# A change to a kernel

A Trainium2 kernel in raw Bass. Each change is traced through the code before it is run; then its result is given, and at the end why.

## The inputs

From the reference program:

~~~python
D_MODEL = 1024
BATCH = 1
SEQ = 512
DEPTH = 1
CHUNK = 64
Q_BLOCK = 128
HEAD_DIM = 64
N_RET_HEADS = 8
N_FOX_HEADS = 8
RET_WIDTH = N_RET_HEADS * HEAD_DIM
FOX_WIDTH = N_FOX_HEADS * HEAD_DIM
MIX_WIDTH = RET_WIDTH + FOX_WIDTH
N_MEM = 256
N_XATTN_HEADS = 4
XATTN_HEAD_DIM = D_MODEL // N_XATTN_HEADS
D_FF = -(-8 * D_MODEL // (3 * 256)) * 256
ROPE_BASE = 10000.0
EPS = 1e-6
NEG_INF = -1e30
IN_SIZES = (RET_WIDTH, RET_WIDTH, RET_WIDTH, RET_WIDTH, FOX_WIDTH, FOX_WIDTH, FOX_WIDTH, N_FOX_HEADS)
IN_WIDTH = sum(IN_SIZES)
MIX_WIDTH_2 = D_MODEL
ATT_WIDTH = MIX_WIDTH_2 // 2
POOL_WIDTH = MIX_WIDTH_2 - ATT_WIDTH
N_Q_HEADS = ATT_WIDTH // HEAD_DIM
N_KV_HEADS = 2
Q_PER_KV = N_Q_HEADS // N_KV_HEADS
KV_WIDTH = N_KV_HEADS * HEAD_DIM
GRID_W = 64
AXIS_ROPE_DIM = HEAD_DIM // 2
ROPE_THETA = 10000.0
POOL_WINDOWS = (2, 4, 8, 16)
N_POOL_GROUPS = len(POOL_WINDOWS)
POOL_GROUP_DIM = POOL_WIDTH // N_POOL_GROUPS
D_FF_2 = 2816
CONV_W = 3
N_MOD = 6
def setup_inputs(seed=0):
    out = dict(first_inputs(seed))
    for name, value in second_inputs(seed + 1).items():
        if name != "x":
            out[name + "_2"] = value
    return out
def setup_inputs(seed=0):
    import zlib
    import numpy as np
    out = dict(_drawn_inputs(seed))
    spreads = {}
    factors = {'g_mix': 2.838,
     'g_ret_out': 6.593,
     'g_fox_q': 8.0,
     'g_fox_k': 8.0,
     'g_xattn': 8.0,
     'g_mem': 8.0,
     'g_xq': 8.0,
     'g_xk': 8.0,
     'g_ffn': 4.169,
     'b_ada_2': 6.301,
     'norm1_g_2': 8.0,
     'q_norm_g_2': 29.671,
     'k_norm_g_2': 27.635,
     'pool_scale_2': 4.209,
     'norm2_g_2': 23.591,
     'conv_b_2': 51.153}
    for name, (base, spread) in spreads.items():
        noise = np.random.default_rng([zlib.crc32(name.encode()), seed]).standard_normal(out[name].shape)
        drawn = base * np.exp(spread * noise) if base else spread * noise
        out[name] = __import__('jax').numpy.asarray(drawn.astype(out[name].dtype))
    for name, factor in factors.items():
        out[name] = (out[name] * factor).astype(out[name].dtype)
    return out
~~~

## The kernel

This version passes the check below. Parts that the changes do not touch are left out, as marked.

~~~python
from contextlib import ExitStack
import numpy as np
import concourse.bass as bass
from concourse import mybir
F32 = mybir.dt.float32
F32R = mybir.dt.float32r
ALU = mybir.AluOpType
ACT = mybir.ActivationFunctionType
AX = mybir.AxisListType
P = 128
T = 512
D = 1024
KT = D // P
TT = T // P
COLS = 256
HEAD = 64
# ... lines 17 to 30 left out
PAD = 8
PADDED = T + 2 * PAD
STREAM = [("mix_fm", 10), ("mix_tm", 4), ("memk", 4), ("memv", 4), ("out", 4), ("xq", 4), ("xo", 4),
          ("ffn", FT), ("down", 12), ("in2", 6), ("out2", 4), ("ffn2", FT), ("down2", 12)]
PAIRS = [("mix_fm", 10), ("mix_tm", 4), ("memk", 4), ("memv", 4), ("out", 4), ("xq", 4), ("xo", 4),
# ... lines 36 to 44 left out
SLAB0 = firsts(STREAM)
PAIR0 = firsts(PAIRS)
# ... lines 47 to 51 left out
C_EPS, C_EPS64, C_ONE, C_MEAN_D, C_MEAN_X, C_HALF = range(6)
def build(nc, w_slabs, x_t, mem_t, par_d, con_d, wff_d, rope1_d, rope2_d, decay_d, sel_d, rcnt_d, ada_d, out_t):
    with ExitStack() as ctx:
        at = [-(-nc.sbuf_base // 64) * 64]
        def sb(name, shape, dt=F32, offset=None):
            size = 4 * int(np.prod(shape[1:]))
            if offset is None:
                offset = at[0]
                at[0] += -(-size // 64) * 64
            return nc.alloc_sbuf_tensor_at(name, shape, dt, offset=offset)
# ... lines 62 to 66 left out
        xh = sb("xh", [P, KT, T], F32R)
        xl_at = at[0]
        xl = sb("xl", [P, KT, T], F32R)
        ret_raw = sb("ret_raw", [P, 4, T], offset=xl_at)
        raw = [sb(f"raw{i}", [P, KT, COLS]) for i in range(2)]
        whi = [sb(f"whi{i}", [P, KT, COLS], F32R) for i in range(2)]
        wlo = [sb(f"wlo{i}", [P, KT, COLS], F32R) for i in range(2)]
# ... lines 74 to 78 left out
        warm = sb("warm", [P, 1])
# ... lines 80 to 84 left out
        tail = at[0]
        def rg_sb(name, shape, kib, dt=F32):
            return sb(name, shape, dt, offset=region + int(kib * 1024))
# ... lines 88 to 119 left out
        fl = rg_sb("fl", [P, FT, T], 44, F32R)
        adar = [sb(f"adar{i}", [P, KT, P], offset=tail + 4096 * i) for i in range(2)]
        adacc = [sb(f"adacc{i}", [P, P], offset=tail + 8192 + 512 * i) for i in range(2)]
        assert tail + 8192 + 1024 <= nc.sbuf_usable_end, (tail + 9216, nc.sbuf_usable_end)
        q2 = rg_sb("q2", [P, 4, T], 0)
        k2 = rg_sb("k2", [P, T], 8)
        v2 = rg_sb("v2", [P, TT, P], 10)
# ... lines 127 to 135 stand in the diff
        k2l = rg_sb("k2l", [P, T], 14, F32R)
        v_fm = rg_sb("v_fm", [P, T], 58)
# ... lines 138 to 143 stand in the diff
        def ccol(i, n=1):
            return con[:, CONSTS["cols"] + i:CONSTS["cols"] + i + n]
        def ring(step, name):
            c = 8 * (step % 4) + 2 * ("max", "bias", "sum", "inverse").index(name)
            return small[:, c:c + 2]
        q_scale, eps_rows, mem_scale, token_root = small[:, 32:64], small[:, 48:52], small[:, 52:54], small[:, 56:60]
        def pcol(name, i=0):
            return par[:, PARAMS[name] + i:PARAMS[name] + i + 1]
        def f(a):
            return a.bitcast(F32)
# ... lines 154 to 157 left out
        wlo_ready = sem("wlo_ready")
        slab_done = sem("slab_done")
        pair_free = sem("pair_free")
# ... lines 161 to 171 left out
        tables_in = sem("tables_in")
# ... lines 173 to 181 left out
        ATT = "scores negmax exp norm tp pt pv hi lo"
        fox = sems("fox", ATT)
        xat = sems("xat", ATT)
        gqa = sems("gqa", ATT)
        xkn = sems("xkn", "sq stat var sd out vsd vscale")
        xqn = sems("xqn", "sq stat var sd")
        qkn = sems("qkn", "sq cp stat sd k out hi lo")
# ... lines 189 to 194 left out
        def _(sp):
# ... lines 196 to 207 left out
            sp.dma_start(wff[:, :, :], wff_d).then_inc(wff_in, 16)
            for u in range(1, 4):
                load_x(u)
            for s in range(2):
                sp.dma_start(raw[s][:, :, :], w_slabs[s]).then_inc(raw_in[s], 16)
            sp.dma_start(rope1[:, :, :], rope1_d).then_inc(mix_tables_in, 16)
            sp.dma_start(sel[:, :], sel_d).then_inc(mix_tables_in, 16)
            for i in range(2):
                sp.dma_start(decay[i][:, :, :], decay_d[i]).then_inc(decay_in[i], 16)
            load_pairs(1, SLAB0["memk"] // 2 + 1)
            for c in range(2, RET_HEADS // 2):
                sp.wait_ge(ret["mul"], 2 * TT * (c - 1))
                sp.dma_start(decay[c % 2][:, :, :], decay_d[c]).then_inc(decay_in[c % 2], 16)
            sp.wait_ge(ret["pv"], RET_HEADS // 2)
            sp.dma_start(memx[:, :, :], mem_t.rearrange("(k p) m -> p k m", p=P)).then_inc(mem_in, 16)
            load_pairs(SLAB0["memk"] // 2 + 1, SLAB0["ffn"] // 2 + 2)
            def load_ada(j, s):
                sp.dma_start(adar[s][:, :, :], ada_d[j]).then_inc(ada_in[s], 16)
            for j in range(2):
                load_ada(j, j)
            with sp.Fori(0, FT // 2) as i:
                for q in range(4):
                    s = q % 2
                    sp.wait_ge(ada["acc"], i * 4 + (q + 1))
                    sp.dma_start(adar[s][:, :, :], ada_d[bass.ds(i * 4 + (q + 2), 1)].rearrange(
                        "o p k n -> (o p) k n")).then_inc(ada_in[s], 16)
                for s in range(2):
                    g = SLAB0["ffn"] + 4 + s
                    sp.wait_ge(wlo_ready, i * 2 + (g - 1))
                    sp.dma_start(raw[s][:, :, :], w_slabs[bass.ds(i * 2 + g, 1)].rearrange(
                        "o p k n -> (o p) k n")).then_inc(raw_in[s], 16)
            first = SLAB0["ffn"] // 2 + 2 + FT // 2
            load_pairs(first, first + 1)
            for j in range(2 * FT + 2, MODS):
                sp.wait_ge(ada["acc"], j - 1)
                load_ada(j, j % 2)
# ... lines 244 to 250 stand in the diff
                sp.wait_ge(pair_free, PAIR0["down2"] + m + 3)
                sp.dma_start(out_v[:, 2 * m:2 * m + 2, :], h[:, 2 * m:2 * m + 2, :]).then_inc(out_done, 16)
            sp.wait_ge(out_done, 4 * 16)
        @block.gpsimd
        def _(pool_e):
            with pool_e.Fori(0, SLABS // 2) as i:
                for s in range(2):
                    pool_e.wait_ge(whi_ready, i * 2 + (s + 1))
                    nc.gpsimd.tensor_tensor(wlo[s][:, :, :], raw[s][:, :, :], f(whi[s][:, :, :]),
                                            ALU.subtract).then_inc(wlo_ready, 1)
        @block.scalar
        def _(act):
            seq = [0]
            def link(ins):
                seq[0] += 1
                ins.then_inc(act_step, 1)
                act.wait_ge(act_step, seq[0])
            def make_hi(g):
                if g >= SLABS:
                    return
                act.wait_ge(raw_in[g % 2], 16 * (g // 2 + 1))
                if g >= 2:
                    act.wait_ge(slab_done, g - 1)
                nc.scalar.activation(whi[g % 2][:, :, :], raw[g % 2][:, :, :], ACT.Copy).then_inc(whi_ready, 1)
            def finish_norm(n, hi, shift, beside):
                act.wait_ge(n["sum"], 1)
                nc.scalar.activation(token_root, att[0][:, 0:TT], ACT.Sqrt, bias=ccol(C_EPS)).then_inc(n["sd"], 1)
# ... lines 278 to 315 left out
            for u in range(4):
                act.wait_ge(slab_done, u + 1)
                for j in range(2):
# ... lines 319 to 322 left out
                    for r in range(4):
                        last = nc.scalar.activation(tmp[t % 2][32 * r:32 * r + 32, :],
# ... lines 325 to 328 left out
            for u in range(4, 8):
# ... lines 330 to 333 left out
                for j in range(2):
                    t = 2 * (u - 4) + j
                    b = lin[2 * (u % 2) + j]
                    dst = (qf if t < 4 else kf)[:, t % 4, :]
                    nc.scalar.activation(squares[t // 4][:, t % 4, :], b[:, :], ACT.Square).then_inc(foxn["sq"], 1)
                    last = nc.scalar.activation(dst, b[:, :], ACT.Copy)
# ... lines 340 to 358 left out
            for u in range(10, 14):
                act.wait_ge(slab_done, u + 1)
                v = vr if u < 12 else vf
                for j in range(2):
                    c0 = (u % 2) * COLS
                    for a in range(2):
                        t = 2 * j + a
                        last = nc.scalar.activation(v[:, t, c0:c0 + COLS], lin[2 * (u % 2) + j][:, a * COLS:(a + 1) * COLS],
# ... lines 367 to 383 left out
            def softmax_act(a, steps, group, tbank, width, blocks, scaled, out, hi_out, extra=None):
                for j in range(steps + 2):
# ... lines 386 to 395 left out
                    if j < steps:
                        act.wait_ge(a["negmax"], j + 1)
                        for e in range(2):
                            n, w = 2 * j + e, width(j)
                            nc.scalar.activation(expd[n % 4][:, 0:w], att[n % 4][:, 0:w], ACT.Exp,
                                                 bias=ring(j, "bias" if scaled else "max")[:, e:e + 1],
                                                 scale=q_scale[:, n:n + 1] if scaled else 1.0,
                                                 accum_out=ring(j, "sum")[:, e:e + 1]).then_inc(a["exp"], 1)
# ... lines 404 to 407 left out
            def fox_hi(c):
                nc.scalar.activation(xh[:, 4 + c, :], lin[2 + c % 2][:, :], ACT.Copy).then_inc(fox["hi"], 1)
            def beside_fox_act(j):
# ... lines 411 to 416 left out
                if 9 <= j < 13:
                    for k in range(2 * (j - 9), 2 * (j - 9) + 2):
                        nc.scalar.activation(memh[:, k, :], memx[:, k, :], ACT.Copy, scale=pcol("g_mem", k)
# ... lines 420 to 426 left out
                    gn_square(u)
                if 0 <= u - 2 < 4:
                    gn_hi(u - 2)
            act.wait_ge(norms["mem"]["sum"], 1)
            nc.scalar.activation(mem_scale, att[1][:, M:M + 2], ACT.Sqrt, bias=ccol(C_EPS)).then_inc(xkn["vsd"], 1)
            for u in range(4):
# ... lines 433 to 445 stand in the diff
            for u in range(4):
# ... lines 447 to 457 stand in the diff
                act.wait_ge(xkn["var"], hd + 1)
                nc.scalar.activation(tmp[hd][:, 0:M], tmp[hd][:, 0:M], ACT.Sqrt).then_inc(xkn["sd"], 1)
            def residual_act(name, n, slabs_per_pair=1, split=None):
                def ahead(u, s):
                    make_hi(SLAB0[name] + u * slabs_per_pair + s + 2)
                if n is not None and split is None:
                    nc.scalar.activation(warm[:, :], ccol(C_ONE), ACT.Sqrt)
                for u in range(4):
                    for s in range(slabs_per_pair - (u == 3)):
                        ahead(u, s)
                    for j in range(2):
# ... lines 469 to 474 stand in the diff
                            act.wait_ge(pair_free, PAIR0[name] + u + 3)
                        if split is not None:
                            hi, gain = split
                            nc.scalar.activation(hi[:, k, :], h[:, k, :], ACT.Copy, scale=pcol(gain, k)).then_inc(n["hi"], 1)
# ... lines 479 to 485 stand in the diff
                g = SLAB0["xq"] + u
                p = PAIR0["xq"] + u
                act.wait_ge(slab_done, g + 1)
                for j in range(2):
                    t = 2 * u + j
                    b = lin[2 * (p % 2) + j]
                    nc.scalar.activation(squares[t // 4][:, t % 4, :], b[:, :], ACT.Square).then_inc(xqn["sq"], 1)
                    last = nc.scalar.activation(qx[:, t, :], b[:, :], ACT.Copy, scale=pcol("g_xq", j))
                last.then_inc(pair_free, 1)
                make_hi(g + 2)
            act.wait_ge(xqn["var"], 1)
            nc.scalar.activation(q_scale[:, 0:16], q_scale[:, 0:16], ACT.Sqrt, scale=float(M)).then_inc(xqn["sd"], 1)
            def xat_hi(hd):
                for j in range(2):
                    nc.scalar.activation(xah[:, 2 * hd + j, :], lin[2 + j][:, :], ACT.Copy).then_inc(xat["hi"], 1)
            softmax_act(xat, 8, 2, lin[0:2], lambda j: M, lambda j: 2, True,
                        lambda n: probt[0][:, 2 * (n // 4 % 2):2 * (n // 4 % 2) + 2, P * (n % 4):P * (n % 4 + 1)], xat_hi)
            residual_act("xo", norms["ffn"], split=(xh, "g_ffn"))
            act.wait_ge(norms["ffn"]["sum"], 1)
            nc.scalar.activation(rstd[:, :], att[0][:, :], ACT.Sqrt, bias=ccol(C_EPS)).then_inc(norms["ffn"]["sd"], 1)
            with act.Fori(0, FT // 2) as i:
                for s in range(2):
                    g = SLAB0["ffn"] + s
                    act.wait_ge(ffn["g"], i * 2 + (s + 1))
                    nc.scalar.activation(tmp[s][:, :], tmp[s][:, :], ACT.Silu).then_inc(ffn["act"], 1)
                    act.wait_ge(raw_in[s], i * 16 + 16 * (g // 2 + 2))
                    nc.scalar.activation(whi[s][:, :, :], raw[s][:, :, :], ACT.Copy).then_inc(whi_ready, 1)
                    act.wait_ge(ffn["y"], i * 2 + (s + 1))
                    nc.scalar.activation(fh[:, bass.ds(i * 2 + s, 1), :].rearrange("p o t -> p (o t)"),
# ... lines 515 to 536 stand in the diff
                        act.wait_ge(qkn["out"], t - 3)
# ... lines 538 to 578 stand in the diff
                        lambda n: probt[n % 2][:, :, P * (n // 2 % 4):P * (n // 2 % 4 + 1)], gqa_hi,
                        beside_gqa_act)
            residual_act("out2", norms["norm2"])
            finish_norm(norms["norm2"], xhi, 3 * KT, lambda: make_hi(SLAB0["ffn2"] + 1))
            with act.Fori(0, FT // 2) as i:
                for s in range(2):
                    g = SLAB0["ffn2"] + s
                    p = (PAIR0["ffn2"] + s) % 2
                    act.wait_ge(slab_done, i * 2 + (g + 1))
                    act.wait_ge(ffn2["pc"], i * 2 + (s + 1))
                    for j in range(2):
                        nc.scalar.activation(tmp[2 * s + j][:, :], lin[2 * p + j][:, :], ACT.Identity,
                                             scale=convp[s][:, 4 * j + 1:4 * j + 2], bias=convp[s][:, 4 * j + 3:4 * j + 4]
                                             ).then_inc(ffn2["cv"], 1)
                    act.wait_ge(raw_in[s], i * 16 + 16 * (g // 2 + 2))
                    nc.scalar.activation(whi[s][:, :, :], raw[s][:, :, :], ACT.Copy).then_inc(whi_ready, 1)
# ... lines 595 to 597 left out
                    nc.scalar.activation(fh[:, bass.ds(i * 2 + s, 1), :].rearrange("p o t -> p (o t)"),
                                         tmp[2 * s + 1][:, :], ACT.Copy).then_inc(ffn2["hi"], 1)
            residual_act("down2", None, 3)
        @block.vector
        def _(dve):
            seq = [0]
            def link(ins):
                seq[0] += 1
                ins.then_inc(dve_step, 1)
                dve.wait_ge(dve_step, seq[0])
            def accumulate(n, u, tiles=(0, 1), last=1):
                for j in tiles:
# ... lines 610 to 616 left out
                    ins = nc.vector.tensor_tensor(rstd[:, :], rstd[:, :], square[:, :], ALU.add)
# ... lines 618 to 653 left out
                    nc.vector.tensor_tensor(wffl[:, :, :], wff[:, :, :], f(wffh[:, :, :]), ALU.subtract).then_inc(ff["lo"], 1)
# ... lines 655 to 661 left out
            for j in range(2):
                ins = nc.vector.tensor_tensor(rope1[:, j, :], rope1[:, j, :], rstd[:, :], ALU.mult)
# ... lines 664 to 680 left out
            for u in range(4):
                for j in range(2):
                    t = 2 * u + j
                    dst = (qr if t < 4 else kr)[:, t % 4, :]
                    dve.wait_ge(rope["copy"], t + 1)
                    ins = nc.vector.tensor_tensor(dst, lin[2 * (u % 2) + j][:, :], rope1[:, 0, :], ALU.mult)
# ... lines 687 to 700 left out
            for t in range(8):
                dst = (qf if t < 4 else kf)[:, t % 4, :]
                sd = squares[t // 4][:, t % 4, :]
# ... lines 704 to 725 left out
                nc.vector.tensor_tensor(xl[:, c, :], tmp[c % 2][:, :], f(xh[:, c, :]), ALU.subtract).then_inc(ret["lo"], 1)
# ... lines 727 to 738 left out
            def softmax_dve(a, steps, group, width, scaled, lo_out, extra=None):
                for j in range(steps + 2):
                    if j < steps:
                        for e in range(2):
                            n = 2 * j + e
                            dve.wait_ge(a["scores"], n + 1)
                            last = nc.vector.tensor_reduce(ring(j, "max")[:, e:e + 1], att[n % 4][:, 0:width(j)], AX.X,
                                                           ALU.max, negate=True)
                        if scaled:
                            link(last)
                            last = nc.vector.tensor_tensor(ring(j, "bias"), ring(j, "max"), q_scale[:, 2 * j:2 * j + 2], ALU.mult)
# ... lines 750 to 802 left out
            def residual(name, n, scale=None, slabs_per_pair=1, split=None, beside=None):
# ... lines 804 to 810 left out
                for u in range(4):
                    p = PAIR0[name] + u
                    for j in range(2):
# ... lines 814 to 819 left out
                        if scale is None:
                            ins = nc.vector.tensor_tensor(h[:, k, :], b[:, :], h[:, k, :], ALU.add)
                        else:
                            ins = nc.vector.scalar_tensor_tensor(h[:, k, :], b[:, :], scale(k), h[:, k, :], ALU.mult, ALU.add)
# ... lines 824 to 842 left out
            for t in range(TT):
                last = nc.vector.tensor_scalar(var[:, :, t], means[:, :, t], eps_rows[:, t:t + 1], None, ALU.add)
# ... lines 845 to 847 left out
            def xat_lo(hd):
                for j in range(2):
                    dve.wait_ge(xat["hi"], 2 * hd + j + 1)
                    last = nc.vector.tensor_tensor(xal[:, 2 * hd + j, :], lin[2 + j][:, :], f(xah[:, 2 * hd + j, :]), ALU.subtract)
# ... lines 852 to 856 left out
            def ada_step(wait_in, wait_mm, s, wait_step):
                wait_in()
                wait_mm()
                for k in range(KT):
                    if k == 0:
                        ins = nc.vector.tensor_scalar(adacc[s][:, :], adar[s][:, 0, :], cact[:, 0:1], None, ALU.mult)
                    else:
                        wait_step(k)
                        ins = nc.vector.scalar_tensor_tensor(adacc[s][:, :], adar[s][:, k, :], cact[:, k:k + 1],
                                                             adacc[s][:, :], ALU.mult, ALU.add)
                    ins.then_inc(ada["step"] if k < KT - 1 else ada["acc"], 1)
            with dve.Fori(0, FT // 2) as i:
                for s in range(2):
                    p = (PAIR0["ffn"] + s) % 2
                    dve.wait_ge(slab_done, i * 2 + (SLAB0["ffn"] + s + 1))
                    nc.vector.tensor_tensor(tmp[s][:, :], lin[2 * p][:, :], rstd[:, :], ALU.mult).then_inc(ffn["g"], 1)
                    nc.vector.tensor_tensor(tmp[2 + s][:, :], lin[2 * p + 1][:, :], rstd[:, :], ALU.mult).then_inc(pair_free, 1)
                    for q in range(2 * s, 2 * s + 2):
# ... lines 875 to 877 left out
                        if q == 2 * s:
                            dve.wait_ge(ffn["act"], i * 2 + (s + 1))
                            dve.wait_ge(pair_free, i * 2 + (PAIR0["ffn"] + s + 3))
                            nc.vector.tensor_tensor(tmp[2 + s][:, :], tmp[s][:, :], tmp[2 + s][:, :], ALU.mult).then_inc(ffn["y"], 1)
                    dve.wait_ge(ffn["hi"], i * 2 + (s + 1))
                    nc.vector.tensor_tensor(fl[:, bass.ds(i * 2 + s, 1), :].rearrange("p o t -> p (o t)"), tmp[2 + s][:, :],
                                            f(fh[:, bass.ds(i * 2 + s, 1), :].rearrange("p o t -> p (o t)")),
                                            ALU.subtract).then_inc(ffn["lo"], 1)
# ... lines 886 to 890 left out
            def modulation():
                dve.wait_ge(ada["mm"], MODS + 2)
                link(nc.vector.tensor_tensor(mod[:, :], att[3][:, 0:MODS], par[:, PARAMS["b_ada"]:PARAMS["b_ada"] + MODS], ALU.add))
                for base, g in ((1, "norm1"), (4, "norm2")):
                    m = mod[:, base * KT:(base + 1) * KT]
                    ins = nc.vector.scalar_tensor_tensor(m, m, 1.0, par[:, PARAMS[g]:PARAMS[g] + KT], ALU.add, ALU.mult)
                ins.then_inc(ada["mod"], 1)
                dve.wait_ge(ada["mod"], 1)
            last_steps(2 * FT)
            residual("down", norms["norm1"], slabs_per_pair=3,
                     beside=lambda u: {1: lambda: last_steps(2 * FT + 2), 2: modulation}.get(u, lambda: None)())
            finish_norm(norms["norm1"], lambda k: mod[:, KT + k:KT + k + 1], xhi, xlo, shift=0)
# ... lines 903 to 934 stand in the diff
                dve.wait_ge(qkn["cp"], t + 1)
                ins = nc.vector.scalar_tensor_tensor(dst, b[:, :], pcol(name), rope2[:, 0, :], ALU.mult, ALU.mult)
                if t in (0, 2, 4):
                    ins.then_inc(pair_free, 1)
                link(nc.vector.scalar_tensor_tensor(tmp[t % 4][:, :], tmp[t % 4][:, :], pcol(name + "_sw"), rope2[:, 1, :],
                                                    ALU.mult, ALU.mult))
                nc.vector.tensor_tensor(dst, dst, tmp[t % 4][:, :], ALU.add).then_inc(qkn["out"], 1)
                if t == 2:
# ... lines 943 to 970 stand in the diff
            softmax_dve(gqa, 16, 4, lambda j: T, True, gqa_lo, beside_gqa_dve)
            residual("out2", norms["norm2"], scale=lambda k: mod[:, 2 * KT + k:2 * KT + k + 1])
            finish_norm(norms["norm2"], lambda k: mod[:, 4 * KT + k:4 * KT + k + 1], xhi, xlo, shift=3 * KT)
            with dve.Fori(0, FT // 2) as i:
                for s in range(2):
                    p = (PAIR0["ffn2"] + s) % 2
# ... lines 977 to 980 left out
                    for j, (t, b) in enumerate(((tg, bg), (tv, bv))):
                        dve.wait_ge(ffn2["cv"], i * 4 + (2 * s + j + 1))
                        nc.vector.scalar_tensor_tensor(t[:, 1:T], b[:, 0:T - 1], convp[s][:, 4 * j:4 * j + 1], t[:, 1:T],
                                                       ALU.mult, ALU.add).then_inc(ffn2["tap"], 1)
                    dve.wait_ge(ffn2["tap"], i * 6 + (3 * s + 1))
                    nc.vector.scalar_tensor_tensor(tg[:, 0:T - 1], bg[:, 1:T], convp[s][:, 2:3], tg[:, 0:T - 1],
                                                   ALU.mult, ALU.add).then_inc(ffn2["tap"], 1)
                    dve.wait_ge(ffn2["tap"], i * 6 + (3 * s + 2))
                    nc.vector.scalar_tensor_tensor(tv[:, 0:T - 1], bv[:, 1:T], convp[s][:, 6:7], tv[:, 0:T - 1],
                                                   ALU.mult, ALU.add).then_inc(pair_free, 1)
                    dve.wait_ge(pair_free, i * 2 + (PAIR0["ffn2"] + s + 3))
# ... lines 992 to 995 left out
                    nc.vector.tensor_tensor(fl[:, bass.ds(i * 2 + s, 1), :].rearrange("p o t -> p (o t)"),
                                            tmp[2 * s + 1][:, :],
                                            f(fh[:, bass.ds(i * 2 + s, 1), :].rearrange("p o t -> p (o t)")),
                                            ALU.subtract).then_inc(ffn2["lo"], 1)
            residual("down2", None, scale=lambda k: mod[:, 5 * KT + k:5 * KT + k + 1], slabs_per_pair=3)
        @block.tensor
        def _(pe):
            def three(out, whi_, wlo_, xhi_, xlo_, first, last):
                nc.tensor.matmul(out, whi_, xhi_, start=first, stop=False)
                nc.tensor.matmul(out, whi_, xlo_, start=False, stop=False)
                return nc.tensor.matmul(out, wlo_, xhi_, start=False, stop=last)
# ... lines 1007 to 1026 left out
            def first_pair(name, ready=None, order=range(KT), between=None, **kw):
                g, p = SLAB0[name], PAIR0[name]
                for s in range(2):
                    pe.wait_ge(wlo_ready, g + s + 1)
                    pe.wait_ge(pair_free, p + s + 1)
                    if s == 1 and between is not None:
                        between()
                    slab_fm((g + s) % 2, p + s, ready=ready if s == 0 else None, order=order, **kw).then_inc(slab_done, 1)
# ... lines 1035 to 1113 left out
            def attention(a, steps, group, tbank, scores, blocks, values, free, between=None):
# ... lines 1115 to 1118 left out
                for j in range(steps + 2):
                    if j < steps:
# ... lines 1121 to 1123 left out
                        pair = [scores(n) for n in (2 * j, 2 * j + 1)]
                        for i, ops in enumerate(zip(*pair)):
                            for out, lhs, rhs in ops:
                                last = i == len(pair[0]) - 1
# ... lines 1128 to 1251 left out
                nc.tensor.matmul(att[3][:, col], adacc[s][:, :], ccol(C_ONE), start=True, stop=True).then_inc(ada["mm"], 1)
            nc.tensor.matmul(att[2][:, 0:1], ident, ccol(C_ONE), start=True, stop=True).then_inc(ada["mm"], 2)
# ... lines 1254 to 1265 left out
            def down(name, parts, beside=None):
                g, p = SLAB0[name], PAIR0[name]
                for m in range(4):
                    pe.wait_ge(pair_free, p + m + 1)
                    for c in range(3):
                        s = (3 * m + c) % 2
                        ks = range(8 * c, min(8 * c + 8, FT))
                        pe.wait_ge(wlo_ready, g + 3 * m + c + 1)
# ... lines 1274 to 1283 left out
                        mm.then_inc(slab_done, 1)
# ... lines 1285 to 1291 left out
            def head_stats(first):
                for c in range(first, first + 2):
                    pe.wait_ge(qkn["sq"], c + 2)
                    for t in range(TT):
                        col = 2 * (TT * c + t)
                        mm = nc.tensor.matmul(att[3][:, col:col + 2], squares[(c + 1) // 4][:, (c + 1) % 4, P * t:P * (t + 1)],
                                              ccol(C_HALF, 2), start=True, stop=True)
                mm.then_inc(qkn["stat"], 1)
            g, p = SLAB0["in2"], PAIR0["in2"]
            for u in range(5):
# ... lines 1302 to 1310 stand in the diff
                    for t in range(TT):
# ... lines 1312 to 1326 stand in the diff
                    pe.wait_ge(qkn["lo"], (3, 3, 4, 5)[c])
                if n == 2:
                    pe.wait_ge(qkn["sd"], 2)
                qh, ql = (q[r:r + HEAD, c, P * t:P * (t + 1)] for q in (q2h, q2l))
                kh, kl = k2h[r:r + HEAD, :], k2l[r:r + HEAD, :]
# ... lines 1332 to 1344 stand in the diff
                if k < 4:
                    pe.wait_ge(gqa["lo"], k + 1)
            first_pair("out2", ready=mixed, order=(4, 5, 6, 7, 0, 1, 2, 3), half=True)
            project("out2", slab_fm, first=2, half=True)
            token_norm(norms["norm2"])
            first_pair("ffn2", ready=lambda k: pe.wait_ge(norms["norm2"]["lo"], k + 1))
            project("ffn2", slab_fm, first=2)
            down("down2", ffn2)
def rope_rows(angle_rows):
    c, s = np.cos(angle_rows.astype(np.float64)), np.sin(angle_rows.astype(np.float64))
    out = np.zeros((P, 2, T), np.float32)
    out[:, 0] = np.concatenate([c, c, c, c])
    out[:, 1] = np.concatenate([-s, s, -s, s])
    return out
def constants():
    pos = np.arange(T, dtype=np.float32)
    inv = (10000.0 ** (-np.arange(0, HEAD, 2, dtype=np.float64) / HEAD)).astype(np.float32)
    rope1 = rope_rows(inv[:, None] * pos[None, :])
    axis = HEAD // 2
# ... lines 1364 to 1376 left out
    src, dst = np.arange(P)[:, None], np.arange(T)[None, :]
# ... lines 1378 to 1384 left out
    rcnt = np.broadcast_to((1.0 / cnt)[None], (P, 4, T))
# ... lines 1386 to 1388 left out
def slabs_of(inputs):
    def fm(w, cols):
        return w.reshape(-1, P, w.shape[1]).transpose(1, 0, 2)[:, :, cols]
    def run(w, lo, hi):
        return [fm(w, np.arange(c, c + COLS)) for c in range(lo, hi, COLS)]
    def paired(a, b):
        return [np.concatenate([fm(a, np.arange(j * P, (j + 1) * P)), fm(b, np.arange(j * P, (j + 1) * P))], axis=2)
                for j in range(FT)]
    def down(w):
        padded = np.concatenate([w, np.zeros((3 * KT * P - FF, D), w.dtype)])
        return [fm(padded[c * KT * P:(c + 1) * KT * P], np.arange(m * COLS, (m + 1) * COLS))
                for m in range(4) for c in range(3)]
    g = {n: np.asarray(inputs[n])[0] for n in inputs if n.startswith("w_")}
    w = g["w_in"]
    out = []
    for lo in (0, 512, 2048, 2560, 1536, 1024, 3072):
        out += run(w, lo, lo + 512)
    out += run(g["w_xkv"], 0, 2 * D) + run(g["w_out"], 0, D) + run(g["w_xq"], 0, D) + run(g["w_xo"], 0, D)
    out += paired(g["w_gate"], g["w_up"]) + down(g["w_down"])
    w = g["w_in_2"]
    q = np.concatenate([hd * HEAD + AXIAL for hd in GQA_ORDER])
    k = 512 + np.concatenate([hd * HEAD + AXIAL for hd in range(2)])
    out += run(w, 768, 1280) + [fm(w, np.concatenate([k, np.arange(640, 768)])), fm(w, q[:COLS]), fm(w, q[COLS:])]
    wp = np.zeros((P, KT, COLS), np.float32)
    wp[:, 0:4, 0:P] = g["w_pool_2"].transpose(1, 0, 2)
    out.append(wp)
    rows = np.concatenate([np.concatenate([np.arange(hd * HEAD, (hd + 1) * HEAD) for hd in GQA_ORDER]), np.arange(512, D)])
    out += run(g["w_out_2"][rows], 0, D)
    out += paired(g["w_up_2"][:, :FF], g["w_up_2"][:, FF:]) + down(g["w_down_2"])
    assert len(out) == SLABS
    return np.stack(out)
def params_of(inputs):
    a = {n: np.asarray(inputs[n]) for n in inputs}
# ... lines 1422 to 1460 left out
~~~

## The check

Each version is built for the chip and then run in the instruction-level simulator with its race detector on. The run must end, and the outputs must be finite and agree with the reference within bounds. A version can fail by a data race, a semaphore race, a deadlock, NaN or inf, wrong values, a read of memory that it has not written, or a refusal by the build. The simulator fills memory that was never written with NaN and refuses most reads of bytes that still belong to an earlier tile. The race detector takes semaphore waits and drains, with what follows from them, as order. Queue order serves between TensorE's matmuls and transposes, except in the row-tile case below; on another engine it does not order a compute instruction's write after an earlier compute instruction's read, whatever the distance. It also counts as data races, when nothing orders them, two engines on one PSUM bank and 32-partition quadrant, reads included; two matmuls from different row tiles of one tiling mode into one bank and quadrant; and two Pool instructions in which different Q7 cores both read or both write the same 16 partitions, the cores being counted from each operand's start partition. A wait on an engine's compute instruction covers its earlier compute instructions. Most reads of SBUF or PSUM bytes last written under another tensor's name are refused, padding included.

## Change 1, to the kernel above

~~~diff
--- before.py
+++ after.py
@@ -127,9 +127,9 @@
         upool = rg_sb("upool", [P, 4, PADDED], 12)
         poolh = rg_sb("poolh", [P, 4, T], 24, F32R)
         pooll = rg_sb("pooll", [P, 4, T], 32, F32R)
-        rcnt = rg_sb("rcnt", [P, 4, T], 40)
-        win = [rg_sb(f"win{i}", [P, PADDED], 48 + 3 * i) for i in range(2)]
-        pooled = [rg_sb(f"pooled{i}", [P, T], 54 + 2 * i) for i in range(2)]
+        rcnt = [rg_sb(f"rcnt{i}", [P, T], kib) for i, kib in enumerate((40, 42, 56, 20.5))]
+        win = [sb(f"win{i}", [P, PADDED], offset=tail + 4 * PADDED * i) for i in range(2)]
+        pooled = [sb(f"pooled{i}", [P, T], offset=tail + 4 * (2 * PADDED + T * i)) for i in range(2)]
         q2h = rg_sb("q2h", [P, 4, T], 40, F32R)
         q2l = rg_sb("q2l", [P, 4, T], 48, F32R)
         k2h = rg_sb("k2h", [P, T], 12, F32R)
@@ -138,6 +138,7 @@
         rope2 = rg_sb("rope2", [P, 2, T], 60)
         lin = [ctx.enter_context(nc.psum_tensor(f"lin{i}", [P, T], F32)) for i in range(4)]
         att = [ctx.enter_context(nc.psum_tensor(f"att{i}", [P, T], F32)) for i in range(4)]
+        pool_banks = [lin[2 * (PAIR0["pool"] % 2):][:2], att[0:2]]
         def cst(name):
             return con[:, CONSTS[name]:CONSTS[name] + P]
         ident, blk64, mean_d, mask = (cst(n) for n in ("ident", "blk64", "mean_d", "mask"))
@@ -244,7 +245,8 @@
             load_pairs(first + 1, SLAB0["in2"] // 2 + 1)
             sp.wait_ge(slab_done, SLAB0["in2"])
             sp.dma_start(rope2[:, :, :], rope2_d).then_inc(tables_in, 16)
-            sp.dma_start(rcnt[:, :, :], rcnt_d).then_inc(tables_in, 16)
+            for q in range(4):
+                sp.dma_start(rcnt[q][:, :], rcnt_d[:, q, :]).then_inc(tables_in, 16)
             load_pairs(SLAB0["in2"] // 2 + 1, SLABS // 2)
             out_v = out_t.rearrange("(k p) t -> p k t", p=P)
             for m in range(4):
@@ -433,13 +435,13 @@
                 g = SLAB0["memk"] + u
                 p = PAIR0["memk"] + u
                 act.wait_ge(slab_done, g + 1)
+                make_hi(g + 2)
                 for j in range(2):
                     t = 2 * u + j
                     b = lin[2 * (p % 2) + j]
                     nc.scalar.activation(squares[0][:, u, j * M:(j + 1) * M], b[:, 0:M], ACT.Square).then_inc(xkn["sq"], 1)
                     last = nc.scalar.activation(kx[:, t, :], b[:, 0:M], ACT.Copy, scale=pcol("g_xk", j))
                 last.then_inc(pair_free, 1)
-                make_hi(g + 2)
                 if u == 0:
                     act.wait_ge(xkn["vscale"], 1)
                 group_norm(u)
@@ -447,11 +449,11 @@
                 g = SLAB0["memv"] + u
                 p = PAIR0["memv"] + u
                 act.wait_ge(slab_done, g + 1)
+                make_hi(g + 2)
                 for b in range(2):
                     last = nc.scalar.activation(vx[:, b, u * COLS:(u + 1) * COLS], lin[2 * (p % 2)][:, b * COLS:(b + 1) * COLS],
                                                 ACT.Copy, scale=mem_scale[:, b:b + 1])
                 last.then_inc(pair_free, 1)
-                make_hi(g + 2)
                 if u < 2:
                     group_norm(4 + u)
             for hd in range(X_HEADS):
@@ -469,6 +471,8 @@
                         if n is None:
                             continue
                         k = 2 * u + j
+                        if split is not None and u == 3 and j == 1:
+                            ahead(3, slabs_per_pair - 1)
                         if j == 0:
                             act.wait_ge(half_added, RESIDUALS[name] + u + 1)
                         else:
@@ -479,7 +483,7 @@
                         if u >= 2 and j == 0:
                             act.wait_ge(n["acc"], u - 1)
                         nc.scalar.activation(tmp[2 * (u % 2) + j][:, :], h[:, k, :], ACT.Square).then_inc(n["sq"], 1)
-                if n is None or split is not None:
+                if n is None:
                     ahead(3, slabs_per_pair - 1)
             residual_act("out", norms["xattn"], split=(xah, "g_xattn"))
             for u in range(4):
@@ -515,22 +519,26 @@
                                          tmp[2 + s][:, :], ACT.Copy).then_inc(ffn["hi"], 1)
             residual_act("down", norms["norm1"], 3)
             finish_norm(norms["norm1"], xhi, 0, lambda: make_hi(SLAB0["in2"] + 1))
-            act.wait_ge(pool["u"], 1)
-            for u in range(2):
+            def pool_in(pair, u):
                 p = PAIR0["in2"] + u
                 act.wait_ge(slab_done, SLAB0["in2"] + u + 1)
-                for j in range(2):
-                    last = nc.scalar.activation(upool[:, 2 * u + j, PAD:PAD + T], lin[2 * (p % 2) + j][:, :], ACT.Copy)
+                act.wait_ge(pair_free, p + 2)
+                for j in range(2):
+                    last = nc.scalar.activation(upool[:, 2 * pair + j, PAD:PAD + T], lin[2 * (p % 2) + j][:, :], ACT.Copy)
                 last.then_inc(pair_free, 1)
-                make_hi(SLAB0["in2"] + u + 2)
-            for q in range(4):
+            def pooled_hi(q):
                 act.wait_ge(pool["pooled"], q + 1)
                 nc.scalar.activation(poolh[:, q, :], pooled[q % 2][:, :], ACT.Copy).then_inc(pool["hi"], 1)
-            for u in range(2, 5):
+            act.wait_ge(pool["u"], 1)
+            pool_in(0, 0)
+            make_hi(SLAB0["in2"] + 2)
+            for q in range(2):
+                pooled_hi(q)
+            for u in range(1, 4):
                 p = PAIR0["in2"] + u
                 act.wait_ge(slab_done, SLAB0["in2"] + u + 1)
-                for j in range(1 if u == 2 else 2):
-                    t = 0 if u == 2 else 2 * (u - 3) + j + 1
+                for j in range(1 if u == 1 else 2):
+                    t = 0 if u == 1 else 2 * (u - 2) + j + 1
                     b = lin[2 * (p % 2) + j]
                     nc.scalar.activation(squares[t // 4][:, t % 4, :], b[:, :], ACT.Square).then_inc(qkn["sq"], 1)
                     if t >= 4:
@@ -538,41 +546,44 @@
                     for r in range(4):
                         last = nc.scalar.activation(tmp[t % 4][32 * r:32 * r + 32, :],
                                                     b[32 * (r ^ 1):32 * (r ^ 1) + 32, :], ACT.Copy)
-                    if u == 2:
+                    if u == 1:
                         last = nc.scalar.activation(v_fm[:, :], lin[2 * (p % 2) + 1][:, :], ACT.Copy)
                     last.then_inc(qkn["cp"], 1)
-                if u < 4:
-                    make_hi(SLAB0["in2"] + u + 2)
-                if u == 3:
+                make_hi(SLAB0["in2"] + u + 2)
+                if u == 2:
                     act.wait_ge(qkn["stat"], 2)
                     nc.scalar.activation(v2[:, :, :], att[1][:, :].rearrange("p (a n) -> p a n", a=TT), ACT.Copy)
                     nc.scalar.activation(rstd[:, :], att[0][:, :], ACT.Sqrt, bias=ccol(C_EPS)).then_inc(qkn["sd"], 1)
-                    for t in (1, 2):
+                if u >= 2:
+                    for t in (2 * u - 3, 2 * u - 2):
                         act.wait_ge(qkn["out"], t + 1)
                         nc.scalar.activation(q2h[:, t - 1, :], q2[:, t - 1, :], ACT.Copy).then_inc(qkn["hi"], 1)
+                if u == 2:
                     act.wait_ge(qkn["k"], 1)
                     nc.scalar.activation(k2h[:, :], k2[:, :], ACT.Copy).then_inc(qkn["hi"], 1)
-            def pool_out(pair):
+            act.wait_ge(qkn["stat"], 4)
+            nc.scalar.activation(q_scale, att[3][:, 0:32], ACT.Sqrt, scale=float(HEAD), bias=ccol(C_EPS64)).then_inc(qkn["sd"], 1)
+            nc.scalar.activation(warm[:, :], ccol(C_ONE), ACT.Exp)
+            pool_in(1, 4)
+            def pool_out(pair, banks):
                 if pair == 0:
                     act.wait_ge(pool["mm"], 1)
                 else:
                     act.wait_ge(slab_done, SLAB0["in2"] + 6)
-                for q in range(2 * pair, 2 * pair + 2):
-                    p = PAIR0["pool"] + pair
-                    nc.scalar.activation(xh[:, 4 + q, :], lin[2 * (p % 2) + q % 2][:, :], ACT.Copy, scale=pcol("pool_scale", q)
+                for j in range(2):
+                    q = 2 * pair + j
+                    nc.scalar.activation(xh[:, 4 + q, :], banks[j][:, :], ACT.Copy, scale=pcol("pool_scale", q)
                                          ).then_inc(pool["hi"], 1)
-            pool_out(0)
-            act.wait_ge(qkn["stat"], 4)
-            nc.scalar.activation(q_scale, att[3][:, 0:32], ACT.Sqrt, scale=float(HEAD), bias=ccol(C_EPS64)).then_inc(qkn["sd"], 1)
-            nc.scalar.activation(warm[:, :], ccol(C_ONE), ACT.Exp)
             def beside_gqa_act(j):
                 if j == 0:
-                    pool_out(1)
-                if 1 <= j < 3:
-                    make_hi(SLAB0["out2"] + j - 1)
-                if 3 <= j < 5:
-                    act.wait_ge(qkn["out"], j + 1)
-                    nc.scalar.activation(q2h[:, j - 1, :], q2[:, j - 1, :], ACT.Copy).then_inc(qkn["hi"], 1)
+                    pool_out(0, pool_banks[0])
+                if j == 1:
+                    make_hi(SLAB0["out2"])
+                if j in (5, 8):
+                    pooled_hi(2 if j == 5 else 3)
+                if j == 17:
+                    make_hi(SLAB0["out2"] + 1)
+                    pool_out(1, pool_banks[1])
             def gqa_hi(c):
                 nc.scalar.activation(xh[:, c, :], lin[c % 2][:, :], ACT.Copy).then_inc(gqa["hi"], 1)
             softmax_act(gqa, 16, 4, lin[2:4], lambda j: T, lambda j: TT, True,
@@ -903,32 +914,31 @@
             link(nc.vector.memset(upool[:, :, 0:PAD], 0.0))
             nc.vector.memset(upool[:, :, PAD + T:PADDED], 0.0).then_inc(pool["u"], 1)
             def pool_lo(q):
-                dve.wait_ge(pool["hi"], q + 1)
+                dve.wait_ge(pool["hi"], (1, 2, 5, 6)[q])
                 nc.vector.tensor_tensor(pooll[:, q, :], pooled[q % 2][:, :], f(poolh[:, q, :]), ALU.subtract
                                         ).then_inc(pool["lo"], 1)
-            dve.wait_ge(tables_in, 32)
-            for q in range(4):
-                dve.wait_ge(pair_free, PAIR0["in2"] + q // 2 + 3)
-                src, span, lo = upool[:, q, :], 1, 0
-                for lv in range(q + 1):
-                    dst = win[lv % 2]
+            def window(q, levels):
+                for lv in levels:
                     if lv == 0:
-                        lo, hi = 1, PADDED
-                        link(nc.vector.tensor_tensor(dst[:, lo:hi], src[:, 0:PADDED - 1], src[:, 1:PADDED], ALU.add))
+                        src, lo, hi = upool[:, q, :], 1, PADDED
+                        link(nc.vector.tensor_tensor(win[0][:, lo:hi], src[:, 0:PADDED - 1], src[:, 1:PADDED], ALU.add))
                     else:
                         d = 2 ** (lv - 1)
-                        link(nc.vector.tensor_tensor(dst[:, lo + d:hi - d], src[:, lo:hi - 2 * d], src[:, lo + 2 * d:hi],
-                                                     ALU.add))
-                        lo, hi = lo + d, hi - d
-                    src = dst
+                        src, lo, hi = win[(lv - 1) % 2], 2 * d, PADDED + 1 - 2 * d
+                        link(nc.vector.tensor_tensor(win[lv % 2][:, lo:hi], src[:, lo - d:hi - d], src[:, lo + d:hi + d], ALU.add))
+            def window_mean(q):
                 t = pooled[q % 2]
-                link(nc.vector.tensor_tensor(t[:, :], src[:, PAD:PAD + T], rcnt[:, q, :], ALU.mult))
+                link(nc.vector.tensor_tensor(t[:, :], win[q % 2][:, PAD:PAD + T], rcnt[q][:, :], ALU.mult))
                 nc.vector.tensor_tensor(t[:, :], t[:, :], upool[:, q, PAD:PAD + T], ALU.subtract).then_inc(pool["pooled"], 1)
-                if q >= 1:
-                    pool_lo(q - 1)
-            pool_lo(3)
+            dve.wait_ge(tables_in, 5 * 16)
+            dve.wait_ge(pair_free, PAIR0["in2"] + 3)
+            for q in range(2):
+                window(q, range(q + 1))
+                window_mean(q)
+            for q in range(2):
+                pool_lo(q)
             for t in range(5):
-                p = PAIR0["in2"] + (2 if t == 0 else 3 + (t - 1) // 2)
+                p = PAIR0["in2"] + (1 if t == 0 else 2 + (t - 1) // 2)
                 b = lin[2 * (p % 2) + (0 if t == 0 else (t - 1) % 2)]
                 dst = k2[:, :] if t == 0 else q2[:, t - 1, :]
                 name = "k_norm" if t == 0 else "q_norm"
@@ -943,28 +953,37 @@
                     dve.wait_ge(qkn["sd"], 1)
                     link(nc.vector.reciprocal(rstd[:, :], rstd[:, :]))
                     nc.vector.tensor_tensor(k2[:, :], k2[:, :], rstd[:, :], ALU.mult).then_inc(qkn["k"], 1)
-                    for i, (lo, full, hi) in enumerate([(q2l[:, 0, :], q2[:, 0, :], q2h[:, 0, :]),
-                                                        (q2l[:, 1, :], q2[:, 1, :], q2h[:, 1, :]),
-                                                        (k2l[:, :], k2[:, :], k2h[:, :])]):
-                        dve.wait_ge(qkn["hi"], i + 1)
+                if t in (2, 4):
+                    tiles = [(q2l[:, i, :], q2[:, i, :], q2h[:, i, :]) for i in (t - 2, t - 1)]
+                    if t == 2:
+                        tiles.append((k2l[:, :], k2[:, :], k2h[:, :]))
+                    for i, (lo, full, hi) in enumerate(tiles):
+                        dve.wait_ge(qkn["hi"], i + (1 if t == 2 else 4))
                         nc.vector.tensor_tensor(lo, full, f(hi), ALU.subtract).then_inc(qkn["lo"], 1)
-            def pool_out(pair):
-                for q in range(2 * pair, 2 * pair + 2):
-                    p = PAIR0["pool"] + pair
-                    dve.wait_ge(pool["hi"], 4 + q + 1)
-                    last = nc.vector.scalar_tensor_tensor(xl[:, 4 + q, :], lin[2 * (p % 2) + q % 2][:, :],
-                                                          pcol("pool_scale", q), f(xh[:, 4 + q, :]), ALU.mult, ALU.subtract)
+            dve.wait_ge(qkn["sd"], 2)
+            link(nc.vector.reciprocal(q_scale, q_scale))
+            def pool_out(pair, banks):
+                for j in range(2):
+                    q = 2 * pair + j
+                    dve.wait_ge(pool["hi"], (3, 4, 7, 8)[q])
+                    last = nc.vector.scalar_tensor_tensor(xl[:, 4 + q, :], banks[j][:, :], pcol("pool_scale", q),
+                                                          f(xh[:, 4 + q, :]), ALU.mult, ALU.subtract)
                 last.then_inc(pair_free, 1)
             def beside_gqa_dve(j):
                 if j == 1:
-                    pool_out(1)
-                if 4 <= j < 6:
-                    dve.wait_ge(qkn["hi"], j)
-                    nc.vector.tensor_tensor(q2l[:, j - 2, :], q2[:, j - 2, :], f(q2h[:, j - 2, :]), ALU.subtract
-                                            ).then_inc(qkn["lo"], 1)
-            pool_out(0)
-            dve.wait_ge(qkn["sd"], 2)
-            link(nc.vector.reciprocal(q_scale, q_scale))
+                    pool_out(0, pool_banks[0])
+                    dve.wait_ge(pair_free, PAIR0["in2"] + 4 + 3)
+                if j in (2, 5):
+                    window(2 if j == 2 else 3, (0, 1))
+                if j in (3, 6):
+                    q = 2 if j == 3 else 3
+                    window(q, range(2, q + 1))
+                if j in (4, 7):
+                    window_mean(2 if j == 4 else 3)
+                if j in (6, 9):
+                    pool_lo(2 if j == 6 else 3)
+                if j == 17:
+                    pool_out(1, pool_banks[1])
             def gqa_lo(c):
                 dve.wait_ge(gqa["hi"], c + 1)
                 nc.vector.tensor_tensor(xl[:, c, :], lin[c % 2][:, :], f(xh[:, c, :]), ALU.subtract).then_inc(gqa["lo"], 1)
@@ -1302,9 +1321,9 @@
                 pe.wait_ge(wlo_ready, g + u + 1)
                 pe.wait_ge(pair_free, p + u + 1)
                 mm = slab_fm(u % 2, p + u, ready=(lambda k: pe.wait_ge(norms["norm1"]["lo"], k + 1)) if u == 0 else None,
-                             middle=(lambda: head_stats(0)) if u == 4 else None)
+                             middle=(lambda: head_stats(2 * (u - 3))) if u >= 3 else None)
                 mm.then_inc(slab_done, 1)
-                if u == 3:
+                if u == 2:
                     pe.wait_ge(qkn["sq"], 1)
                     nc.tensor.matmul(att[0][:, :], blk64, squares[0][:, 0, :], start=True, stop=True).then_inc(qkn["stat"], 1)
                     pe.wait_ge(qkn["cp"], 1)
@@ -1312,15 +1331,12 @@
                         mm = nc.tensor.transpose(att[1][:, P * t:P * (t + 1)], v_fm[:, P * t:P * (t + 1)], ident)
                     mm.then_inc(qkn["stat"], 1)
             def mix_pool(pair):
-                pe.wait_ge(pair_free, PAIR0["pool"] + pair + 1)
-                for q in range(2 * pair, 2 * pair + 2):
+                for j in range(2):
+                    q = 2 * pair + j
                     pe.wait_ge(pool["lo"], q + 1)
-                    mm = three(lin[2 * ((PAIR0["pool"] + pair) % 2) + q % 2][:, :], whi[1][:, q, 0:P], wlo[1][:, q, 0:P],
+                    mm = three(pool_banks[pair][j][:, :], whi[1][:, q, 0:P], wlo[1][:, q, 0:P],
                                poolh[:, q, :], pooll[:, q, :], True, True)
-                return mm
-            pe.wait_ge(wlo_ready, g + 6)
-            mix_pool(0).then_inc(pool["mm"], 1)
-            head_stats(2)
+                mm.then_inc(slab_done if pair else pool["mm"], 1)
             def gqa_scores(n):
                 c, t, r = n // 8, n // 2 % 4, HEAD * (n % 2)
                 if n % 8 == 0:
@@ -1332,13 +1348,19 @@
                 return [(att[n % 4][:, :], q, k) for q, k in ((qh, kh), (qh, kl), (ql, kh))]
             def gqa_free(c):
                 if c == 0:
-                    pe.wait_ge(pair_free, PAIR0["out2"] + 2)
+                    pe.wait_ge(pair_free, PAIR0["in2"] + 4 + 3)
                 if c >= 2:
                     pe.wait_ge(gqa["lo"], c - 1)
             def gqa_between(j):
                 if j == 0:
-                    mix_pool(1).then_inc(slab_done, 1)
-                    pe.wait_ge(pair_free, PAIR0["out2"] + 1)
+                    pe.wait_ge(wlo_ready, g + 6)
+                    pe.wait_ge(pair_free, PAIR0["pool"] + 1)
+                    mix_pool(0)
+                if j == 2:
+                    pe.wait_ge(pair_free, PAIR0["pool"] + 3)
+                if j == 16:
+                    pe.wait_ge(gqa["exp"], 30)
+                    mix_pool(1)
             attention(gqa, 16, 4, lin[2:4], gqa_scores, lambda j: TT,
                       lambda c: pair_product(lin[c % 2], lambda s, r: v2[:, s, r:r + HEAD], c, False), gqa_free, gqa_between)
             def mixed(k):
~~~

### Trace

1. The hunks, in order.
- rcnt becomes four [P,T] tensors at 40, 42, 56 and 20.5 KiB. win and pooled move to `tail`.
- pool_banks is added: one lin pair, then att[0:2].
- Four rcnt DMAs on tables_in replace one.
- In ACT memk/memv, `make_hi(g + 2)` moves ahead of the copies.
- In residual_act with a split, `ahead(3, ...)` moves to u=3, j=1.
- In ACT in2, pool input is now u=0 and u=4, k/v is u=1, and q is u=2,3. pool_out and pooled_hi are partly moved beside gqa.
- DVE window code is split, with new pool["hi"] thresholds. q2 lows move to t=2,4. The k/q loop reads pairs 1,2,3.
- In PE in2, head_stats runs at u=3,4 and the k/v statistics at u=2. mix_pool moves into gqa_between, with new pair_free waits.

2. rcnt placement. upool is 4*528*4 = 8448 bytes from 12 KiB, so it ends at 20.25 KiB. rcnt3 covers 20.5 to 22.5 and poolh starts at 24. rcnt2 covers 56 to 58, between q2l (48 to 56) and v_fm (58). rcnt0 and rcnt1 lie under q2h[:,0] and q2h[:,1]. Does ACT overwrite them too soon? It waits `qkn["out"], t + 1` with t=1,2, and DVE increments qkn["out"] after both early window_mean calls. That is ordered. The DMAs follow `sp.wait_ge(slab_done, SLAB0["in2"])`, so PE has finished with fh and fl there.

3. upool against k2h/k2l. k2h is bytes 12288 to 14336 and k2l 14336 to 16384. upool tiles 0 and 1 end at 12288+4224 = 16512. Tiles 2 and 3, used late, start there with their padding untouched. The late pool input is not clobbered.

4. win and pooled. win takes tail+0 to 4224 and pooled tail+4224 to 8320, reaching adacc[0] at 8192 to 8704. Is adacc[0] still read by PE? `dve.wait_ge(ada["mm"], MODS + 2)` in modulation covers those matmuls, and the adar loads were consumed by DVE. The end 8320 is below the asserted 9216. Closed.

5. make_hi moves. memk's make_hi(g+2) waits slab_done g+1, the wait just passed. In residual_act with one slab per pair, the moved call makes SLAB0+5 and waits slab_done SLAB0+4. PE's fourth slab needs pair_free p+4, met by freeing pair 1, which ACT's u=3 work does not gate. No cycle shows.

6. pair_free counts. Pair i, once freed, brings the count to i+3. With in2 base b:
- `pool_in(0, 0)` waits b+2 and makes b+3.
- DVE t=0 makes b+4, t=2 makes b+5, t=4 makes b+6.
- `pool_in(1, 4)` waits p+2 = b+6 and makes b+7.
- DVE pool_out(0) first waits pool["hi"] 3 and 4, which ACT increments after pool_in(1,4), so it makes b+8.

Could DVE's increment come before ACT's and meet the b+7 wait? No: the wait on the later ACT instruction covers pool_in. PE waits b+6 before mix_pool(0), b+7 in gqa_free(0) and b+8 at j=2. Where the first softmax transpose stands relative to j=2 is in left-out lines.

7. Other counts. qkn["sq"] goes 1 (k), 2,3 (u=2), 4,5 (u=3). head_stats(0) inside PE u=3 needs 3 and head_stats(2) inside u=4 needs 5, both from slabs already complete. qkn["stat"] is 2 after u=2, then 3 and 4. qkn["hi"] is 1,2,3 at u=2 and 4,5 at u=3, and DVE waits 1..3 then 4,5. pool["hi"] is 1,2 (pooled 0,1), 3,4 (pool_out 0), 5,6 (pooled 2,3 at j=5,8), 7,8 (pool_out 1). The DVE tuples `(1, 2, 5, 6)` and `(3, 4, 7, 8)` match.

8. att reuse by mix_pool(1). It writes att[0] and att[1] at j=16 after `gqa["exp"], 30`. Scores n=28,29 are the last in att[0] and att[1], while n=30,31 use att[2] and att[3]. Exps 0..29 have then been read, and negmax orders DVE's reductions before them. The PSUM bank and quadrant rule in the Trainium skill's "PSUM — Partial Sum Buffer" is respected. pool_out(1) waits slab_done in2+6, which this mix supplies, and make_hi(out2+1) waits that same value.

9. Window arithmetic. Level 1 has d=1, lo=2 and hi=PADDED-1, reading src[1:PADDED-2] and src[3:PADDED]. The old code had lo+1=2 and hi-1=527. Level 2 has d=2, lo=4, hi=525; old 2+2 and 527-2. Level 3 has d=4, lo=8, hi=521; old 4+4 and 525-4. They are equal. For q=2 levels 0,1 run at j=2 and level 2 at j=3, with the result in win[0] = win[q % 2]. For q=3 it is win[1]. Correct.

10. Do the weight slabs follow the new order of in2? The kernel now takes pair 0 as pool tiles 0,1; pair 1 as k (bank 0) and v (bank 1); pairs 2,3 as q; pair 4 as pool tiles 2,3. PE streams slabs in sequence: `slab_fm(u % 2, p + u, ...)`, slab SLAB0["in2"]+u. On the host:
`out += run(w, 768, 1280) + [fm(w, np.concatenate([k, np.arange(640, 768)])), fm(w, q[:COLS]), fm(w, q[COLS:])]`.
That gives in2+0 = columns 768..1023, in2+1 = 1024..1279, in2+2 = k/v, in2+3 = first q half, in2+4 = second q half. No hunk touches slabs_of.

11. Could a loader reorder them? The first load is `w_slabs[s]` and the ffn loop reads `w_slabs[bass.ds(i * 2 + g, 1)]`, indexed by slab number. load_pairs is left out, but its body is unchanged. The earlier kernel consumed u=0,1 as pool and u=2 as k/v, which is exactly the host order, so the unchanged loader delivers that order.

12. Effect by trips. At u=1, `v_fm` is copied from bank 1 and `k2` built from bank 0, both products of pool columns 1024..1279. At u=2 (t=1,2) the tiles called q2[0], q2[1] are really k and v. At u=3, q2[2], q2[3] hold the first q half. At u=4, upool[2], upool[3] receive the second q half. The head norms divide by a root with eps, so all stays finite, and every buffer is written. Attention and half of the pooled mix are computed from the wrong projections, and out2 and everything after carry it.

13. Weighing. Semaphores, banks and lifetimes traced close in the printed lines, except the unseen transpose position. The slab order fault occurs on every schedule, raises no race and no NaN, and changes the second block's mixing output wholesale. The forecast is finite outputs that disagree with the reference.

Verdict before the run: it gives wrong values (chance of passing: 4 in 100).

### Result

The version failed with a data race.

~~~text
RaceCondition: Single-core race (core 0)
READ(xh_50) without proper synchronization with prior op WRITE(xh_50) which is Activation instruction #570, but this READ is only synchronized with Activation instructions through #568.
Prior Instruction I-1307 : ACT Activation wait:S[slab_done]>=74 out=[dt.float32r@xh_50_set+3072:[[4096, 128], [1, 512]]] in=[dt.float32@att0_set:[[512, 128], [1, 512]], 0, dt.float32@par_59_set+106:[[299, 128], [1, 1]], 0] func=ActivationFunctionType.Copy  update:S[pool_hi]++1
Current Instruction I-6440 :  PE Matmult out=[dt.float32@lin2_set:[[512, 128], [1, 512]]] in=[dt.float32r@xh_50_set+3072:[[4096, 128], [1, 512]], dt.float32r@whi0_55_set+1536:[[2048, 128], [1, 128]]] start_tensor_calc=False stop_tensor_calc=False tile_size=(128, 128) tile_position=(0, 0) 
~~~

## Trying a fix

PE's `Matmult` I-6440 into `lin2` reads `xh` at element 3072, tile 6. ACT #570 (I-1307), `pool_out(1)` for q=2, wrote it; PE is ordered only through #568. `first_pair("out2")` waits `PAIR0["out2"] + 1`, the count that `pool_out(0)` makes, and `mixed` waits for nothing when `k >= 4`. The change moved `pool_out(1)` to j=17 and dropped the out2+2 wait in `gqa_free`, so the wait at s=1 comes too late. PE needs count out2+2 before tile 6: that DVE increment follows `pool["hi"]` 7 and 8, covering `xh` and `xl` of tiles 6 and 7, while tiles 4 and 5 may start early. Step 10's slab fault is separate: the host must send pool, k/v, q, q, pool.

~~~diff
--- before.py
+++ after.py
@@ -1365,4 +1365,6 @@
                       lambda c: pair_product(lin[c % 2], lambda s, r: v2[:, s, r:r + HEAD], c, False), gqa_free, gqa_between)
             def mixed(k):
+                if k == 6:
+                    pe.wait_ge(pair_free, PAIR0["out2"] + 2)
                 if k < 4:
                     pe.wait_ge(gqa["lo"], k + 1)
@@ -1431,5 +1433,6 @@
     q = np.concatenate([hd * HEAD + AXIAL for hd in GQA_ORDER])
     k = 512 + np.concatenate([hd * HEAD + AXIAL for hd in range(2)])
-    out += run(w, 768, 1280) + [fm(w, np.concatenate([k, np.arange(640, 768)])), fm(w, q[:COLS]), fm(w, q[COLS:])]
+    out += run(w, 768, 1024) + [fm(w, np.concatenate([k, np.arange(640, 768)])), fm(w, q[:COLS]), fm(w, q[COLS:])]
+    out += run(w, 1024, 1280)
     wp = np.zeros((P, KT, COLS), np.float32)
     wp[:, 0:4, 0:P] = g["w_pool_2"].transpose(1, 0, 2)
~~~

The new wait is met by `pool_out(1)` on DVE, which depends on `mix_pool(1)` and ACT but not on out2, so no cycle arises. Tile 7 is covered by the same count. The host list keeps six in2 slabs, with the pool weight still last, and now matches the five projections. The remaining risk is a later hidden race or a left-out loader or helper that behaves unexpectedly; a pass is likely. Chance of passing: 88 in 100.

The patched version passed the check.

The run confirms that the race is gone and the outputs agree, though not on a chip. The wait orders the fault's reads, so it cures the fault; neither hunk was tested alone. The value that the try gives `pool_out(0)` rests on the left-out pair table. With this `order`, tiles 0 to 3 also queue behind the wait at tile 6.

## Why change 1 failed

The rule, which the message applies, is that a read needs a wait that covers another engine's write. Before the change `gqa_free(0)` waited `PAIR0["out2"] + 2`, after both pool_outs, so `mixed` needed no wait of its own for k of 4 and above.

The second fault has its own rule: PE takes weight slabs by position, so the order in which `slabs_of` stacks them must match the order in which the kernel consumes them.

The Trainium skill's overview says that engines synchronize only through semaphores, so a chip could read old `xh` too; not run.

The trace in hindsight. No step visited the consumer of the moved pool output. Step 8 checked `mix_pool(1)` and the att banks and stopped at `pool_out(1)`. Step 6 counted pair_free to b+8 and never reached b+9 or asked who waits for it. Step 13 then said that semaphores, banks and lifetimes "traced close". The printed `mixed`, which waits only for k < 4, the order starting `(4, 5, 6, 7`, and the removed `PAIR0["out2"] + 2` wait would have shown the gap.

Steps 10 to 12 name a second fault: the host still stacks both pool slabs first. The patched version mends it and passes. That agrees with the finding, though the failing run stopped at the race, its values were not compared, and no run had the wait without the new slab order. The verdict of wrong values missed because step 13 saw no race, and the unguarded read of xh ended the run first.

To carry over. When a producer is moved later, or a wait is lowered or removed, list every reader of the output, including tiles read out of order. For each reader, recount the semaphore value that the waits ahead of it must reach.
